# A change to a kernel

A Trainium2 kernel in raw Bass. Each change is traced through the code before it is run; then its result is given, and at the end why.

## The inputs

From the reference program:

~~~python
D_MODEL = 1024
BATCH = 1
SEQ = 1024
DEPTH = 2
DEC_BATCH = 8
DEC_SEQ = 1
PAST_LEN = 4096
PAGE_SIZE = 128
N_META = 16
N_A_LAYERS = DEPTH // 2
N_B_LAYERS = DEPTH - N_A_LAYERS
HG_HEADS = 8
HG_KDIM = 128
HG_VDIM = D_MODEL // HG_HEADS
HG_FDIM = HG_HEADS * HG_KDIM
HG_CHUNK = 64
LB_FLOOR = 1e-30
MLA_HEADS = 8
KV_LORA = 256
Q_LORA = 384
NOPE_DIM = 128
ROPE_DIM = 64
V_DIM = 128
ROPE_THETA = 10000.0
ATTN_SCALE = (NOPE_DIM + ROPE_DIM) ** -0.5
Q_BLOCK = 128
MASK_VALUE = -1e30
D_FF = 4 * D_MODEL
EPS = 1e-6
kernel_name = "yoco_hgrn2_mla_decoder_step"
~~~

The reference program's inputs, by name, type and shape:

~~~text
x_prompt: float32 [1, 1024, 1024]
x_sample: float32 [8, 1, 1024]
state_hgrn: float32 [1, 8, 8, 128, 128]
cache_ckv: float32 [320, 128, 256]
cache_krope: float32 [320, 128, 64]
page_table: int32 [8, 32]
meta_tokens: float32 [16, 1024]
norm_mix: float32 [2, 1024]
norm_mlp: float32 [2, 1024]
norm_final: float32 [1024]
hg_wq: float32 [1, 1024, 1024]
hg_wf: float32 [1, 1024, 1024]
hg_wi: float32 [1, 1024, 1024]
hg_wg: float32 [1, 1024, 1024]
hg_gnorm: float32 [1, 1024]
hg_wo: float32 [1, 1024, 1024]
hg_lower_bounds: float32 [1, 1024]
norm_kv: float32 [1024]
w_dkv: float32 [1024, 256]
kv_norm: float32 [256]
w_kr: float32 [1024, 64]
w_uk: float32 [256, 8, 128]
w_uv: float32 [256, 8, 128]
w_dq: float32 [1, 1024, 384]
q_norm: float32 [1, 384]
w_uq: float32 [1, 384, 8, 192]
w_o: float32 [1, 1024, 1024]
w_up: float32 [2, 1024, 4096]
w_down: float32 [2, 4096, 1024]
~~~

## The kernel

This version passes the check below. Parts that the changes do not touch are left out, as marked.

~~~python
from contextlib import ExitStack
import numpy as np
import concourse.bass as bass
from concourse import mybir
F32 = mybir.dt.float32
F32R = mybir.dt.float32r
I32 = mybir.dt.int32
ALU = mybir.AluOpType
ACT = mybir.ActivationFunctionType
AX = mybir.AxisListType
P = 128
D = 1024
KD = D // P
SEQ, N_META, DEC = 1024, 16, 8
PROMPT = N_META + SEQ
NTOK = PROMPT + DEC
NB = 3
TC = 350
T = NB * TC
NT = -(-NTOK // P)
FULL = PROMPT // P
TAIL = PROMPT - FULL * P
# ... lines 23 to 25 left out
KV, QL, NOPE, ROPE = 256, 384, 128, 64
KC, KQ = KV // P, QL // P
D_FF = 4 * D
# ... lines 29 to 32 left out
ATTN_SCALE = (NOPE + ROPE) ** -0.5
# ... lines 34 to 57 left out
def setup(nc, ctx, dram):
    k = Core()
    k.nc, k.dram = nc, dram
    def sb(name, shape, dt=F32):
        return ctx.enter_context(nc.sbuf_tensor(name, shape, dt))
    def sem(name):
        return ctx.enter_context(nc.semaphore(name))
# ... lines 65 to 69 left out
    k.w_raw = sb("w_raw", [P, 2, WB])
# ... lines 71 to 75 left out
    k.rstd = sb("rstd", [P, T])
    k.ident = sb("ident", [P, P])
    k.ones = sb("ones", [P, P])
    k.eps = sb("eps", [P, 1])
# ... lines 80 to 83 left out
    k.g_back = sb("g_back", [P, KD])
# ... lines 85 to 92 left out
    k.w_split = sem("w_split")
    k.w_used = sem("w_used")
    k.w_hi_done = sem("w_hi_done")
# ... lines 96 to 140 left out
    nc, slot = k.nc, n % 2
    raw, high, low = (w[:, slot, 0:width] for w in (k.w_raw, k.w_hi, k.w_lo))
# ... lines 143 to 148 left out
    slot = n % 2
# ... lines 150 to 152 left out
def split_scaled(k, pool, n, width, gain, count):
    nc, slot = k.nc, n % 2
    raw, high, low = (w[:, slot, 0:KD * width] for w in (k.w_raw, k.w_hi, k.w_lo))
# ... lines 156 to 179 left out
def w_parts(k, slot, width, at=0, m=P):
    return lambda part, t: (k.w_hi if part == "hi" else k.w_lo)[:, slot, t * width + at:t * width + at + m]
def banks(k, slot, m=P):
    return [k.G[0:m, slot, c, 0:TC] for c in range(NB)]
def tile(k, slot, m=P):
# ... lines 185 to 194 left out
def norm_act_root(k, act, width, root, g):
    act.wait_ge(k.g_done, g + 1)
    k.nc.scalar.activation(in3(root), tile(k, g % 2), ACT.Sqrt, bias=k.eps[:, 0:1],
                           scale=1.0 / width).then_inc(k.root_ready, 1)
# ... lines 199 to 230 left out
        last = k.nc.tensor.matmul(k.G[:, g % 2, c, 0:TC], k.ones[:, :], total[:, c * TC:(c + 1) * TC],
                                  start=True, stop=True)
    last.then_inc(k.g_done, 1)
def load_tokens(k):
# ... lines 235 to 237 left out
    with ExitStack() as mem:
        x_in = mem.enter_context(nc.sbuf_tensor("x_in", [P, NT, D], F32))
        table = mem.enter_context(nc.sbuf_tensor("table", [P, DEC], I32))
        quarter = mem.enter_context(nc.sbuf_tensor("quarter", [P, 2, DEC], I32))
        table_in, numbered = passing_sem(k, "table_in"), passing_sem(k, "numbered")
        first, last, consts, ident_in, filled = (passing_sem(k, n) for n in (
            "x_first", "x_last", "consts", "ident_in", "filled"))
        pairs = [(t, min(t + 2, FULL)) for t in range(1, FULL, 2)]
        middle = [passing_sem(k, f"x_middle{j}") for j in range(len(pairs))]
# ... lines 247 to 325 left out
SIDE = 32
# ... lines 327 to 332 left out
EARLY_TILES = (1, 2, 3, 4, 5)
# ... lines 334 to 339 left out
    at, out = 0, {}
# ... lines 341 to 345 left out
def hgrn(k, w_out):
    nc, dr = k.nc, k.dram
    n_early = len(EARLY_HEADS)
    n_tiles = len(EARLY_TILES)
    assert sum(STEPS) == n_early * n_tiles
    w0, g0, m0, sq0, x0, nn0 = k.n_w, k.n_g, k.n_m, k.n_sq, k.n_x, k.n_norm
# ... lines 352 to 364 left out
    with ExitStack() as mem:
        def sb(name, shape, dt=F32):
            return mem.enter_context(nc.sbuf_tensor(name, shape, dt))
# ... lines 368 to 380 left out
        S = sb("S", [P, NT + 1, P])
# ... lines 382 to 388 left out
        total, root, sq = K, Q, qf
# ... lines 390 to 412 left out
        rooted, inverted = sem("rooted"), sem("inverted")
# ... lines 414 to 424 left out
        with nc.Block() as block:
            @block.sync
            def _(sp):
# ... lines 428 to 430 left out
                def store(h):
                    sp.wait_ge(o_ready, h + 1)
                    sp.dma_start(o_scratch[bass.ds(h, 1)].rearrange("o p t -> (o p) t"),
                                 o_head[:, :]).then_inc(o_stored, 16)
# ... lines 435 to 472 left out
            def _(pe):
# ... lines 474 to 586 left out
                def both(h):
                    for slot in range(SLOTS):
                        rec(h, slot)
                        gemm(h + 1, slot)
# ... lines 591 to 646 left out
            def _(act):
# ... lines 648 to 685 left out
                def rec(h, slot):
# ... lines 687 to 749 left out
                    elif slot == 14:
                        b, n = use(h, "sums")
                        act.wait_ge(k.m_done, n + 1)
                        nc.scalar.activation(root_rows, k.M[0:NB * SIDE, b, 0:TC], ACT.Sqrt,
                                             bias=k.eps[0:NB * SIDE, 0:1], scale=1.0 / P).then_inc(k.m_free[b], 1)
                        unit_out(h, "sums")
                        act.sem_inc(rooted, 1)
                def both(h):
                    for slot in range(SLOTS):
                        rec(h, slot)
                        if slot == 3:
                            evac(h, 3)
                        elif slot in (9, 10):
                            evac(h + 1, slot - 9)
# ... lines 764 to 769 left out
                def high(head):
                    src = o_head[:, :] if head >= HEADS - 2 else o_back[:, head, :]
                    if head >= HEADS - 2:
                        act.wait_ge(o_ready, head + 1)
                    else:
                        act.wait_ge(back[head], 16)
                    nc.scalar.activation(x_hi[:, head, :], src, ACT.Copy).then_inc(k.hi_ready, 1)
# ... lines 777 to 788 left out
            def _(dve):
# ... lines 790 to 803 left out
                raw, e, share, rest, floor = (lb[:, :, j] for j in range(5))
# ... lines 805 to 811 left out
                def take(i, j):
                    g = i * 4 + g0 + 1 + j
                    dst = (q_new, f_new, v_new[:, :], z_new[:, :])[j]
                    dve.wait_ge(k.g_done, g + 1)
                    ins = nc.vector.tensor_tensor(in3(dst), tile(k, (g0 + 1 + j) % 2), in3(k.rstd[:, :]),
                                                  ALU.mult)
                    ins.then_inc(k.g_free, 1)
                    dve.wait_ge(k.g_free, g + 1)
                    dve.sem_inc(staged if j == 2 else lin, 1)
# ... lines 821 to 954 left out
                def both(h):
                    for slot in range(SLOTS):
                        rec(h, slot)
                        if slot in LOW_AT:
                            weight_low(h, LOW_AT.index(slot) + 1)
                        if slot == 12:
                            prepare_keys()
                        if slot == 13:
                            prepare_queries()
                        if slot == 3:
                            take(h, 3)
                        elif slot == 5:
                            gate(h, 3)
                        elif slot == 7:
                            take(h + 1, 0)
                        elif slot == 10:
                            take(h + 1, 1)
                            gate(h + 1, 0)
                        elif slot == 11:
                            gate(h + 1, 1)
                            take(h + 1, 2)
# ... lines 976 to 991 left out
                def add(n):
                    add_tile(k, dve, g_out0 + n, (g_out0 + n) % 2, OUT_TILES[n])
                h = HEADS - 1
                adds_after = {3: 0, 7: 1, 10: 2, 13: 3}
                for slot in range(SLOTS):
                    rec(h, slot)
                    if slot == 3:
                        take(h, 3)
                    elif slot == 5:
                        gate(h, 3)
                    for n in LOWS_AT[slot] if slot < len(LOWS_AT) else ():
                        low(n)
# ... lines 1004 to 1014 stand in the diff
REC_LINKS = 32
def free_block(k, pe, g):
    pe.wait_ge(k.g_done, g)
    pe.sem_inc(k.w_used, 1)
def first_product(k, pe, n, g, slot, g_slot, x, x0, nk, width, norm=None):
    if k.w_held:
        pe.sem_inc(k.w_used, 1)
    pe.wait_ge(k.w_split, n + 3)
    pe.wait_ge(k.g_free, g - 1)
    for t in range(nk):
        if norm and t == nk - 1:
            norm()
        pe.wait_ge(k.x_ready, x0 + t + 1)
        last = products(k.nc, banks(k, g_slot), w_parts(k, slot, width), x, (t,), nk)
    last.then_inc(k.g_done, 1)
    k.w_held = True
def block_product(k, pe, n, g, slot, g_slot, x, nk, width, at=(0,), m=P, own=False):
# ... lines 1032 to 1038 left out
        last = products(k.nc, outs, w, x, range(1, nk), nk)
# ... lines 1040 to 1046 left out
GROUP = 4
GROUPS = D_FF // (GROUP * P)
W_GROUP, G_GROUP = 4, 8
HALF = PROMPT // 2 + DEC // 2
QUARTER = HALF // 2
PAIRS = D_FF // (2 * P)
KH = KD // 2
OP_BYTES = KH * HALF * 4
PIECE = KH * P * 4
HALF_BYTES = HALF * 4
HALF_ROOM = -(-HALF_BYTES // 32) * 32
RINGS = 4
# ... lines 1059 to 1072 stand in the diff
        out += [(e, i) for e in last if i < PAIRS]
    return out
def product_order():
    out = []
    for i in range(PAIRS + 1):
        for e, lag in (("P1", 0), ("P4", 1), ("P2", 0), ("P3", 1), ("P6", 0), ("P5", 0), ("P7", 0)):
            if 0 <= i - lag < PAIRS:
                out.append((e, i - lag))
# ... lines 1081 to 1102 stand in the diff
        self.k, self.layer, self.latent_next = k, layer, latent_next
        self.up, self.down = k.dram["w_up"][layer], k.dram["w_down"][layer]
        def sem(name):
            if layer == 0:
                k.mlp_sems[name] = k.lasting_sem("f_" + name)
            return k.mlp_sems[name]
        self.up_done, self.early_out, self.taken, self.quarter, self.squared = (
            sem(n) for n in ("up_done", "early_out", "taken", "quarter", "squared"))
        self.a_stored = [sem(f"a_stored{j}") for j in range(RINGS)]
        self.raw_in = {x: sem("raw_" + x) for x in ("A11", "A12", "A21", "A22")}
        self.summed, self.w_high, self.w_ready = sem("summed"), sem("w_high"), sem("w_ready")
        self.x_exact, self.x_high, self.x_low = sem("x_exact"), sem("x_high"), sem("x_low")
        self.sq_there, self.sq_summed, self.norm_done, self.rooted, self.scaled = (
            sem(n) for n in ("sq_there", "sq_summed", "norm_done", "rooted", "scaled"))
        self.h_kept, self.h_back = sem("h_kept"), [sem(f"h_back{t}") for t in range(KD - 1)]
        self.a_in = [sem(f"a_in{j}") for j in range(GROUP)]
        self.a_hi_there, self.a_ready, self.cleared = sem("a_hi_there"), sem("a_ready"), sem("a_cleared")
        self.w0, self.g0 = k.n_w, k.n_g
# ... lines 1121 to 1127 left out
    def at(self, name, value):
        return value + self.layer * TOTALS[name]
    def place(self, first_at, later_at, tail_at, ua, x_hi, x_lo, g_before):
# ... lines 1131 to 1135 left out
        def at(name, shape, dt, offset):
            return nc.alloc_sbuf_tensor_at(f"{name}_{layer}", shape, dt, offset=offset)
        self.op_hi, self.op_lo, self.op_raw = {}, {}, {}
# ... lines 1139 to 1145 left out
        self.early = {x: at(x, [P, HALF], F32, e_at + n * HALF_ROOM) for n, x in enumerate(("E1", "E2", "E3"))}
        self.ring = [at(f"ring{n}", [P, HALF], F32, e_at + (3 + n) * HALF_ROOM) for n in range(RINGS)]
        assert (3 + RINGS) * HALF_ROOM + 6 * OP_BYTES <= 2 * X_BYTES
        self.sq = at("sq", [P, 2, HALF], F32, tail_at)
        tail = [tail_at + 2 * HALF_BYTES + n * PIECE for n in range(4)]
        raw, hi, lo = k.w_raw_at, k.w_hi_at, k.w_lo_at
# ... lines 1152 to 1154 left out
        self.w_raw, self.w_hi, self.w_lo = ({}, {}), ({}, {}), ({}, {})
# ... lines 1156 to 1166 left out
        self.total = k.rstd[:, 0:2 * HALF].rearrange("p (c n) -> p c n", c=2)
    def both(self, slot):
        if slot == "b":
            return self.k.M[:, :, 0:QUARTER]
        n = {"a1": 2, "a0": 4 * (1 - self.s), "c": 4 * self.s}[slot]
        return self.k.G[:, :, :, :].rearrange("p a b n -> p (a b) n")[:, n:n + 2, 0:QUARTER]
    def bank(self, slot, c):
        return self.both(slot)[:, c, :]
    def residual(self, t):
        return self.k.h[:, t, :]
    def side(self, t, c):
        return self.k.h[:, t, c * HALF:(c + 1) * HALF]
    def gain(self, t):
        return self.k.g_mlp[:, self.layer, t:t + 1]
    def square(self, t):
        return self.ua[:, t % 2, :]
# ... lines 1183 to 1186 left out
    def buffer(self, g):
        return 0 if g == 0 else 2 - g % 2
    def load_raw(self, sp, x, p):
        slot = "S3" if x == "A21" else x
        row, col = int(x[2]) - 1, 2 * p + int(x[1]) - 1
        src = self.up[:, col * P:(col + 1) * P].rearrange("(j two p) n -> p two j n", two=2, p=P)[:, row, :, :]
# ... lines 1193 to 1199 stand in the diff
        f, c = 2 * p + int(x[1]) - 1, int(x[2]) - 1
        sp.dma_start(self.k.kept_a[f, :, c * HALF:(c + 1) * HALF],
                     self.ring[(n - 1) % RINGS][:, :]).then_inc(self.a_stored[(n - 1) % RINGS], 16)
    def load_a(self, sp, g, j, buffer):
        src = self.k.kept_a[bass.ds(g * GROUP + j, 1), :, 0:2 * HALF].rearrange("o p n -> (o p) n")
        sp.dma_start(self.a_raw[buffer][:, j, 0:2 * HALF], src).then_inc(self.a_in[j], 16)
    def load_h(self, sp, t):
        sp.dma_start(self.k.h[:, t, :], self.k.kept_h[t]).then_inc(self.h_back[t], 16)
    def load_down(self, sp, n, g, j):
        load_block(self.k, sp, n, j % 2, GROUP, 2 * P,
                   rows_of(self.down, GROUP, j * 2 * P, 2 * P, g * (GROUP * P)))
    def sp(self, sp, final):
        k, w0, g0 = self.k, self.w0, self.g0
        sp.wait_ge(k.w_split, w0 - 2 + 3)
        for x in ("A11", "A21", "A22", "A12"):
            self.load_raw(sp, x, 0)
        for t in range(KD - 1):
            final(t)
# ... lines 1218 to 1229 stand in the diff
                for x in ("A11", "A21", "A12"):
                    self.load_raw(sp, x, i + 1)
                sp.wait_ge(self.up_done, self.at("up_done", PRODUCT["P4", i - 1]))
                self.load_raw(sp, "A22", i + 1)
            self.store(sp, "C22", i - 1)
            self.store(sp, "C21", i - 1)
            if i == PAIRS - 1:
                sp.wait_ge(self.up_done, self.at("up_done", PRODUCT["P2", i]))
                for j in range(GROUP):
# ... lines 1239 to 1245 left out
        last = PAIRS - 1
# ... lines 1247 to 1268 left out
        with sp.Fori(0, GROUPS // 2 - 1) as i:
# ... lines 1270 to 1272 left out
                step(g, 2 - half)
        self.load_down(sp, self.w_at(GROUPS - 1) + 3, GROUPS - 1, 3)
        if self.latent_next:
            for j in range(2):
                load_block(k, sp, self.w_next + j, j, KD, P, rows_of(k.dram["w_dkv"], KD, j * P, P))
# ... lines 1278 to 1286 stand in the diff
        if self.latent_next:
            split_scaled(k, pool, self.w_next, P, k.g_kv[:, :], k.n_scaled + 1)
    def act(self, act, final):
        k, nc = self.k, self.k.nc
        copy = ACT.Copy
        def high_scaled(x, j, t, c):
            nc.scalar.activation(self.op_hi[x][:, j, :], self.side(t, c), copy,
                                 scale=self.gain(t)).then_inc(self.x_high, 1)
        def exact(x, j, t, c):
            nc.scalar.activation(self.op_raw[x][:, j, :], self.side(t, c), copy,
                                 scale=self.gain(t)).then_inc(self.x_high, 1)
        def high(x, j):
            act.wait_ge(self.x_exact, self.at("x_exact", EXACT_X[x, j]))
            nc.scalar.activation(self.op_hi[x][:, j, :], self.op_raw[x][:, j, :], copy).then_inc(self.x_high, 1)
# ... lines 1301 to 1305 left out
        def weight(x, p):
            if x[0] == "A":
                act.wait_ge(self.raw_in[x], self.at("raw_in", 16 * (p + 1)))
            else:
                act.wait_ge(self.summed, self.at("summed", SUM[x, p]))
            nc.scalar.activation(self.w_hi[p % 2][x][:, :, :], self.w_raw[p % 2][x][:, :, :],
                                 copy).then_inc(self.w_high, 1)
        def early(e, x, p):
            act.wait_ge(self.up_done, self.at("up_done", PRODUCT[x, p]))
            if p > 0:
                act.wait_ge(self.taken, self.at("taken", TAKEN[{"E1": "C11", "E2": "C12", "E3": "C22"}[e], p - 1]))
            dst = self.early[e][:, :].rearrange("p (c n) -> p c n", c=2)
            nc.scalar.activation(dst, self.both(f"a{p % 2}"), copy).then_inc(self.early_out, 1)
        def square(x, p):
            n = QUARTERS[x, p]
            act.wait_ge(self.quarter, self.at("quarter", n))
            ring = self.ring[(n - 1) % RINGS][:, :]
            nc.scalar.activation(ring, ring, ACT.Square).then_inc(self.squared, 1)
        def high_a(g, j, buffer, n):
            act.wait_ge(self.a_in[j], self.at("a_in", n))
# ... lines 1326 to 1381 stand in the diff
            square("C21", i - 1)
            square("C11", i)
            if i + 1 < PAIRS:
                weight("S2", i + 1)
                weight("S1", i + 1)
            square("C12", i - 1)
            early("E2", "P6", i)
            if i + 1 < PAIRS:
                for x in ("S3", "A22", "S4"):
                    weight(x, i + 1)
        for j in range(GROUP):
            high_a(0, j, 0, 16)
        last = PAIRS - 1
# ... lines 1395 to 1409 left out
    def pe(self, pe):
        k, nc, w0, g0, w_at, g_at = self.k, self.k.nc, self.w0, self.g0, self.w_at, self.g_at
        def product(x, p, slot, first=False):
            a, b = OPERANDS[x]
            pe.wait_ge(self.w_ready, self.at("w_ready", WEIGHT[a, p]))
            w = {"hi": self.w_hi[p % 2][a], "lo": self.w_lo[p % 2][a]}
            moving = {"hi": self.op_hi[b], "lo": self.op_lo[b]}
            for j in range(KH):
                if p == 0:
                    pe.wait_ge(self.x_low, self.at("x_low", LOW_X[b, j]))
                for u, v in ORDER:
                    for c in range(2):
                        last = nc.tensor.matmul(self.bank(slot, c), w[u][:, j, :],
                                                moving[v][:, j, c * QUARTER:(c + 1) * QUARTER],
                                                start=(first and j == 0 and (u, v) == ORDER[0]),
# ... lines 1425 to 1435 stand in the diff
            pe.wait_ge(k.m_free[b], k.m_read[b])
# ... lines 1437 to 1453 stand in the diff
            pe.wait_ge(self.early_out, self.at("early_out", EARLY_OUT["E1", i]))
# ... lines 1455 to 1462 stand in the diff
        last = PAIRS - 1
        pe.wait_ge(self.early_out, self.at("early_out", EARLY_OUT["E3", last]))
        product("P4", last, f"a{last % 2}")
        pe.wait_ge(self.taken, self.at("taken", TAKEN["C22", last]))
        product("P3", last, "c")
        def moving(buffer):
            return act_parts(self.a_hi[buffer], self.a_lo[buffer])
        def group(g, buffer):
            pe.wait_ge(self.a_ready, self.at("a_ready", (g + 1) * GROUP))
            for j in range(GROUP):
# ... lines 1473 to 1493 left out
    def dve_tile(self, dve, t, added):
# ... lines 1495 to 1500 left out
        if t % 2 == 0:
            dve.wait_ge(self.x_high, self.at("x_high", HIGH_X["B11", j]))
            nc.vector.scalar_tensor_tensor(out=self.op_lo["B11"][:, j, :], in0=self.side(t, 0), scalar=g,
                                           in1=self.op_hi["B11"][:, j, :], op0=ALU.mult,
                                           op1=ALU.subtract).then_inc(self.x_low, 1)
            dve.wait_ge(self.x_high, self.at("x_high", HIGH_X["Y1", j]))
            raw = self.op_raw["T1"][:, j, :]
            nc.vector.scalar_tensor_tensor(out=raw, in0=self.side(t, 1), scalar=g, in1=raw, op0=ALU.mult,
                                           op1=ALU.subtract).then_inc(self.x_exact, 1)
        else:
            dve.wait_ge(k.g_free, added)
            dve.wait_ge(self.x_exact, self.at("x_exact", EXACT_X["T1", j]))
            nc.vector.scalar_tensor_tensor(out=self.op_raw["T2"][:, j, :], in0=self.side(t, 1), scalar=g,
                                           in1=self.op_raw["T1"][:, j, :], op0=ALU.mult,
                                           op1=ALU.subtract).then_inc(self.x_exact, 1)
            dve.wait_ge(self.x_high, self.at("x_high", HIGH_X["B21", j]))
# ... lines 1517 to 1524 stand in the diff
                ins = nc.vector.tensor_copy(self.total[:, c, :], self.sq[:, c, :])
            else:
# ... lines 1527 to 1542 stand in the diff
            dve.wait_ge(self.up_done, self.at("up_done", PRODUCT["P3", p - 2]))
        if x in ("S2", "S4"):
            dve.wait_ge(self.summed, self.at("summed", SUM[{"S2": "S1", "S4": "S2"}[x], p]))
        out, a, b, op = {"S1": ("S1", "S3", "A22", ALU.add), "S2": ("S2", "S1", "A11", ALU.subtract),
                         "S3": ("S3", "S3", "A11", ALU.subtract), "S4": ("S4", "A12", "S2", ALU.subtract)}[x]
        self.k.nc.vector.tensor_tensor(raw[out][:, :, :], raw[a][:, :, :], raw[b][:, :, :],
                                       op).then_inc(self.summed, 1)
    def dve(self, dve):
        k, nc, g0, g_at, g_last = self.k, self.k.nc, self.g0, self.g_at, self.g_last
        def halves(ap):
            return ap.rearrange("p (c n) -> p c n", c=2)
        def scale(ring, src, c):
# ... lines 1555 to 1611 stand in the diff
                self.sum_weights(dve, "S4", i + 1)
        def clear(buffer):
            nc.vector.memset(self.a_hi[buffer][:, :, 2 * HALF:T].bitcast(F32), 0.0).then_inc(self.cleared, 1)
            nc.vector.memset(self.a_lo[buffer][:, :, 2 * HALF:T].bitcast(F32), 0.0).then_inc(self.cleared, 1)
        def low_a(g, j, buffer):
            dve.wait_ge(self.a_hi_there, self.at("a_hi_there", g * GROUP + j + 1))
            at = slice(0, 2 * HALF)
            nc.vector.tensor_tensor(self.a_lo[buffer][:, j, at], self.a_raw[buffer][:, j, at],
                                    self.a_hi[buffer][:, j, at], ALU.subtract).then_inc(self.a_ready, 1)
        last = PAIRS - 1
# ... lines 1622 to 1627 left out
        def add(g, t):
            dve.wait_ge(k.g_done, g + t + 1)
            h = in3(k.h[:, t, :])
            nc.vector.tensor_tensor(h, h, tile(k, (g0 + t) % 2), ALU.add).then_inc(k.g_free, 1)
# ... lines 1632 to 1653 left out
        if self.latent_next:
            norm = (self.residual, None, self.square, self.x_hi, self.x_lo, k.rstd[:, :], self.sq_next, self.x_next)
# ... lines 1656 to 1665 left out
def alloc_keys(k, mem):
    keys = Keys()
    def sb(name, shape, dt=F32):
        return mem.enter_context(k.nc.sbuf_tensor(name, shape, dt))
# ... lines 1670 to 1684 left out
        last = k.nc.tensor.matmul(k.G[0:ROPE, g[1], c, 0:TC], rot, src[:, c * TC:(c + 1) * TC],
                                  start=True, stop=True)
# ... lines 1687 to 1689 left out
def latents(k, keys):
    nc, dr = k.nc, k.dram
    w0, g0, m0, sq0, x0, nn0 = k.n_w, k.n_g, k.n_m, k.n_sq - KD, k.n_x - KD, k.n_norm
# ... lines 1693 to 1697 left out
    with ExitStack() as mem:
        def sb(name, shape, dt=F32):
            return mem.enter_context(nc.sbuf_tensor(name, shape, dt))
# ... lines 1701 to 1708 left out
        sq = scratch[:, 0:2 * T].rearrange("p (a n) -> p a n", a=2)
        total = scratch[:, 2 * T:3 * T]
# ... lines 1711 to 1716 left out
        with nc.Block() as block:
# ... lines 1718 to 1733 left out
            def _(pool):
                nc.gpsimd.memset(keys.rot[:, :], 0.0).then_inc(cleared, 1)
                for j in range(1, 6):
                    width, gain = ROPE if j == 2 else P, k.g_kv[:, :] if j <= 2 else k.g_mix[:, 1, :]
# ... lines 1738 to 1740 left out
            def _(act):
# ... lines 1742 to 1753 left out
                nc.scalar.activation(in3(total[:, :]), tile(k, (g0 + G_CN) % 2), ACT.Sqrt, bias=k.eps[:, 0:1],
                                     scale=1.0 / KV).then_inc(c_root, 1)
# ... lines 1756 to 1900 left out
def prompt_attention(k, keys, scratch):
    nc, dr = k.nc, k.dram
    w0, sq0, x0 = k.n_w, k.n_sq, k.n_x
# ... lines 1904 to 1921 left out
        for side in between(s):
# ... lines 1923 to 1955 left out
    with ExitStack() as mem:
        def sb(name, shape, dt=F32):
            return mem.enter_context(nc.sbuf_tensor(name, shape, dt))
# ... lines 1959 to 1970 left out
        top, bottom, total, share = (sb("a_" + n, [P, 4]) for n in ("top", "bottom", "total", "share"))
# ... lines 1972 to 1979 left out
        summed, rooted, inverted, back, back_out = (sem(n) for n in ("summed", "rooted", "inverted", "back", "back_out"))
# ... lines 1981 to 1991 left out
        def bank(x):
            n = number[x]
            return flat[:, FIRST_BANKS[n] if n < len(FIRST_BANKS) else FILL_BANK, :]
# ... lines 1995 to 1998 left out
        with nc.Block() as block:
# ... lines 2000 to 2146 left out
            def _(act):
                act.dma_start(causal[:, :], dr["causal"]).then_inc(consts, 16)
                def high(x):
                    kind, h, c = x
                    if h >= 2:
                        act.wait_ge(scored, FULL * (h - 1))
                    if kind == "q":
                        act.wait_ge(piece_out, number[x] + 1)
                        nc.scalar.activation(qn[h % 2]["hi"][:, cols(c)], q32[:, c % 2, :], ACT.Copy).then_inc(hi_there, 1)
                    elif kind == "k":
                        act.wait_ge(piece_done, number[x] + 1)
                        nc.scalar.activation(kn[h % 2]["hi"][:, cols(c, KEY_COLS_1)], bank(x), ACT.Copy).then_inc(hi_there, 1)
# ... lines 2159 to 2164 left out
                def exps(s):
# ... lines 2166 to 2169 left out
                    nc.scalar.activation(prob[:, s % 2, 0:n_keys], slot(s)[:, 0:n_keys], ACT.Exp,
                                         bias=bottom[:, s % 4:s % 4 + 1], scale=ATTN_SCALE,
# ... lines 2172 to 2195 left out
                nc.scalar.activation(root_rows, k.M[0:NB * SIDE, 0, 0:TC], ACT.Sqrt, bias=k.eps[0:NB * SIDE, 0:1],
                                     scale=1.0 / QL).then_inc(rooted, 1)
# ... lines 2198 to 2338 left out
LANE = 32
# ... lines 2340 to 2347 left out
HEAD_ORDER = (2, 3, 4, 5, 6, 7, 0, 1)
# ... lines 2349 to 2353 left out
def sample_attention(k, scratch):
# ... lines 2355 to 2357 left out
    with ExitStack() as mem:
        def sb(name, shape, dt=F32):
            return mem.enter_context(nc.sbuf_tensor(name, shape, dt))
# ... lines 2361 to 2381 left out
        weight = pt[:, :, :].rearrange("p a n -> p (a n)").rearrange("p (c n) -> p c n", n=LANE)
# ... lines 2383 to 2390 left out
        w0, g0 = k.n_w, k.n_g
# ... lines 2392 to 2403 left out
        late = sb("late", [P, TAIL])
# ... lines 2405 to 2429 left out
        S, T_BANK = k.M[:, 0, :], k.M[:, 1, :]
# ... lines 2431 to 2522 left out
                def high(x):
                    act.wait_ge(o_loaded[load_of(x[0])], 16 * len(LOADS[load_of(x[0])]))
                    nc.scalar.activation(hi_o[:, x[0], part(x)], o_in[:, x[0], part(x)], ACT.Copy).then_inc(o_hi_there, 1)
# ... lines 2526 to 2927 left out
def finish(k):
# ... lines 2929 to 2932 left out
    with ExitStack() as mem:
        def sb(name, shape, dt=F32):
            return mem.enter_context(nc.sbuf_tensor(name, shape, dt))
        gain, squares, y = sb("y_gain", [P, D]), sb("y_squares", [P, D]), sb("y", [P, NT, D])
        total, root, inverse = (sb("y_" + n, [P, NT]) for n in ("total", "root", "inverse"))
        stored, y_there, consts, summed, rooted = (k.sem("y_" + n) for n in (
            "stored", "there", "consts", "summed", "rooted"))
        def turned(t):
            return k.G[0:P if t < FULL else LAST, (g0 + t) % 2, 0:2, :]
        def halves(ap):
            return ap.rearrange("p (b n) -> p b n", b=2)
# ... lines 2944 to 2991 left out
def program(nc, dram):
    with ExitStack() as ctx:
# ... lines 2994 to 2997 left out
        with ExitStack() as mem:
# ... lines 2999 to 3001 left out
            mem.enter_context(nc.sbuf_tensor("xg_room", [P, 2 * KD, T], F32R))
# ... lines 3003 to 3051 left out
~~~

## The check

Each version is built for the chip and then run in the instruction-level simulator with its race detector on. The run must end, and the outputs must be finite and agree with the reference within bounds. A version can fail by a data race, a semaphore race, a deadlock, NaN or inf, wrong values, a read of memory that it has not written, or a refusal by the build. The simulator fills memory that was never written with NaN and refuses most reads of bytes that still belong to an earlier tile.

## Change 1, to the kernel above

~~~diff
--- before.py
+++ after.py
@@ -1004,11 +1004,9 @@
                     if slot in adds_after:
                         add(adds_after[slot])
                 low(n_early)
-                for n in range(n_tiles - 1, 2 * n_tiles + 1):
-                    add(n)
+                add(n_tiles - 1)
                 for t in range(KD):
-                    if t >= KD - 2:
-                        add(2 * n_tiles + 1 + t - (KD - 2))
+                    add(n_tiles + t)
                     m.dve_tile(dve, t, FINAL_ADD[t] + g_out0)
                 m.dve(dve)
                 k.n_dve = link.base + link.n
@@ -1059,14 +1057,16 @@
 OPERANDS = {"P1": ("A11", "B11"), "P2": ("A12", "B21"), "P3": ("S4", "B22"), "P4": ("A22", "T4"),
             "P5": ("S1", "T1"), "P6": ("S2", "T2"), "P7": ("S3", "T3")}
 WEIGHTS = ("A11", "A12", "S2", "S1", "S3", "A22", "S4")
-SUMS = ("S1", "S2", "S3", "S4")
+SUMS = ("S1", "S3", "S2", "S4")
 FIRST_X, LATER_X = ("B11", "B21", "T2", "T1"), ("T3", "T4", "B22")
 LAST_WEIGHT_AT = ("A11", "A12", "S2", "S1", "S3", "A22", "S4")
 def counted(*events):
     return {e: n + 1 for n, e in enumerate(events)}
-def in_steps(early, late, middle=(), last=()):
-    out = []
-    for i in range(PAIRS + 1):
+def weight_order(p):
+    return WEIGHTS if p else ("S3", "A22", "A11", "A12", "S2", "S1", "S4")
+def in_steps(early, late, middle=(), last=(), first=()):
+    out = list(first)
+    for i in range(2 if first else 0, PAIRS + 1):
         out += [(e, i - 1) for e in early if i > 0]
         out += [(e, i) for e in middle if i < PAIRS]
         out += [(e, i - 1) for e in late if i > 0]
@@ -1081,22 +1081,24 @@
     return out
 PRODUCT = counted(*product_order())
 EARLY_OUT = counted(*in_steps(("E3",), (), ("E1",), ("E2",)))
-QUARTERS = counted(*in_steps(("C22", "C21"), ("C12",), ("C11",)))
+QUARTERS = counted(*in_steps(("C22", "C21"), ("C12",), ("C11",), first=(
+    ("C11", 0), ("C21", 0), ("C22", 0), ("C12", 0), ("C11", 1))))
 TAKEN = counted(*[e for e in QUARTERS if e[0] != "C21"])
-WEIGHT = counted(*[(x, p) for p in range(PAIRS) for x in WEIGHTS])
+WEIGHT = counted(*[(x, p) for p in range(PAIRS) for x in weight_order(p)])
 SUM = counted(*[(x, p) for p in range(PAIRS) for x in SUMS])
-LOW_X = counted(*[(x, j) for j in range(KH) for x in FIRST_X], *[(x, j) for x in LATER_X for j in range(KH)])
-HIGH_X = counted(*[(x, j) for j in range(KH) for x in ("B11", "Y1", "T1", "B21", "T2")],
-                 *[("Y2", j) for j in range(KH)], *[("T3", j) for j in range(KH)],
+LOW_X = counted(*[(x, j) for j in range(KH) for x in ("B11", "B21", "T1", "T2")], *[(x, j) for x in LATER_X for j in range(KH)])
+HIGH_X = counted(*[(x, j) for j in range(KH - 1) for x in ("B11", "Y1", "T1", "B21", "T2")],
+                 *[(x, KH - 1) for x in ("B11", "Y1", "T1", "B21")], ("Y2", 0), ("Y2", 1), ("T2", KH - 1),
+                 *[("Y2", j) for j in range(2, KH)], *[("T3", j) for j in range(KH)],
                  *[("T4", j) for j in range(KH)], *[("B22", j) for j in range(KH)])
 EXACT_X = counted(*[(x, j) for j in range(KH) for x in ("T1", "T2")], *[("T3", j) for j in range(KH)],
-                  *[("T4a", j) for j in range(KH)], *[("T4", j) for j in range(KH)])
+                  *[(x, j) for j in range(KH) for x in ("T4a", "T4")])
 SQUARE = counted(*[(t, c) for t in range(KD) for c in range(2)])
 TOTALS = {"up_done": len(PRODUCT), "early_out": len(EARLY_OUT), "taken": len(TAKEN), "quarter": len(QUARTERS),
           "squared": len(QUARTERS), "a_stored": 16 * len(QUARTERS) // RINGS, "raw_in": 16 * PAIRS, "summed": len(SUM),
           "w_high": len(WEIGHT), "w_ready": len(WEIGHT), "x_exact": len(EXACT_X), "x_high": len(HIGH_X),
-          "x_low": len(LOW_X), "sq_there": len(SQUARE), "sq_summed": len(SQUARE), "norm_done": 1, "rooted": 2,
-          "scaled": 1, "h_kept": 16 * (KD - 1), "h_back": 16, "a_in": 16 * GROUPS, "a_hi_there": GROUP * GROUPS,
+          "x_low": len(LOW_X), "sq_there": len(SQUARE), "sq_summed": len(SQUARE), "norm_done": 2, "rooted": 2,
+          "scaled": 2, "h_kept": 16 * (KD - 1), "h_back": 16, "a_in": 16 * GROUPS, "a_hi_there": GROUP * GROUPS,
           "a_ready": GROUP * GROUPS, "cleared": 6}
 class Mlp:
     def __init__(self, k, layer, latent_next=False):
@@ -1193,7 +1195,7 @@
         sp.dma_start(self.w_raw[p % 2][slot][:, :, :], src).then_inc(self.raw_in[x], 16)
     def raw_used(self, sp, p):
         sp.wait_ge(self.summed, self.at("summed", SUM["S4", p]))
-        sp.wait_ge(self.w_high, self.at("w_high", WEIGHT["A22", p]))
+        sp.wait_ge(self.w_high, self.at("w_high", WEIGHT["A22" if p else "A12", p]))
     def store(self, sp, x, p):
         n = QUARTERS[x, p]
         sp.wait_ge(self.squared, self.at("squared", n))
@@ -1218,12 +1220,21 @@
             sp.dma_start(k.kept_h[t], k.h[:, t, :]).then_inc(self.h_kept, 16)
         sp.wait_ge(self.h_kept, self.at("h_kept", 16 * (KD - 1)))
         sp.wait_ge(self.x_high, self.at("x_high", HIGH_X["Y2", KH - 1]))
-        sp.wait_ge(self.x_exact, self.at("x_exact", EXACT_X["T4", KH - 1]))
         self.raw_used(sp, 0)
-        for x in ("A11", "A21", "A22", "A12"):
-            self.load_raw(sp, x, 1)
-        self.store(sp, "C11", 0)
-        for i in range(1, PAIRS):
+        for j, names in ((0, ("A11", "A12")), (2, ("A21", "A22"))):
+            sp.wait_ge(self.x_exact, self.at("x_exact", EXACT_X["T4", j]))
+            for x in names:
+                self.load_raw(sp, x, 1)
+        sp.wait_ge(self.up_done, self.at("up_done", PRODUCT["P7", 0]))
+        self.raw_used(sp, 1)
+        for x in ("A11", "A21", "A12"):
+            self.load_raw(sp, x, 2)
+        sp.wait_ge(self.up_done, self.at("up_done", PRODUCT["P4", 0]))
+        self.load_raw(sp, "A22", 2)
+        for x in ("C11", "C21", "C22", "C12"):
+            self.store(sp, x, 0)
+        self.store(sp, "C11", 1)
+        for i in range(2, PAIRS):
             if i + 1 < PAIRS:
                 sp.wait_ge(self.up_done, self.at("up_done", PRODUCT["P7", i - 1]))
                 self.raw_used(sp, i)
@@ -1278,9 +1289,10 @@
     def pool(self, pool):
         k, nc = self.k, self.k.nc
         for p in range(PAIRS):
-            for x in WEIGHTS:
+            for x in weight_order(p):
+                last_use = {"A11": "S2"}.get(x, "S4") if p else {"S3": "S3", "A22": "S3", "A11": "S2"}.get(x, "S4")
                 pool.wait_ge(self.w_high, self.at("w_high", WEIGHT[x, p]))
-                pool.wait_ge(self.summed, self.at("summed", SUM["S3" if x == "A11" else "S4", p]))
+                pool.wait_ge(self.summed, self.at("summed", SUM[last_use, p]))
                 nc.gpsimd.tensor_tensor(self.w_lo[p % 2][x][:, :, :], self.w_raw[p % 2][x][:, :, :],
                                         self.w_hi[p % 2][x][:, :, :], ALU.subtract).then_inc(self.w_ready, 1)
         split_blocks(k, pool, W_GROUP * GROUPS, n0=self.w0)
@@ -1326,56 +1338,75 @@
             at = slice(0, 2 * HALF)
             nc.scalar.activation(self.a_hi[buffer][:, j, at], self.a_raw[buffer][:, j, at],
                                  copy).then_inc(self.a_hi_there, 1)
+        def exact_22(j):
+            exact("B22", j, 2 * j + 1, 1)
+        def root(c):
+            act.wait_ge(self.norm_done, self.at("norm_done", c + 1))
+            nc.scalar.activation(self.sq[:, c, :].rearrange("p (c n) -> p c n", c=2), self.both("b"), ACT.Sqrt,
+                                 bias=k.eps[:, 0:1], scale=1.0 / D).then_inc(self.rooted, 1)
+        last_j = KH - 1
         for j in range(KH):
             even, odd = 2 * j, 2 * j + 1
             final(even)
             high_scaled("B11", j, even, 0)
+            if j == last_j:
+                weight("A11", 0)
+                weight("A12", 0)
             exact("T1", j, even, 0)
+            if j == last_j:
+                weight("S2", 0)
             high("T1", j)
             squares(even)
-            if j == KH - 1:
-                for x in ("A11", "A12", "S2"):
-                    weight(x, 0)
             final(odd)
             high_scaled("B21", j, odd, 0)
+            if j == last_j:
+                exact_22(0)
+                exact_22(1)
             high("T2", j)
+            if j == last_j:
+                early("E1", "P1", 0)
+                exact_22(2)
+                exact_22(3)
+                weight("S1", 0)
             squares(odd)
+            if j == last_j - 1:
+                act.wait_ge(k.w_split, self.w0 + 2)
+                weight("S3", 0)
+                weight("A22", 0)
         for j in range(KH):
-            exact("B22", j, 2 * j + 1, 1)
-        act.wait_ge(k.w_split, self.w0 + 2)
-        weight("S1", 0)
-        early("E1", "P1", 0)
-        high("T3", 0)
-        high("T3", 1)
-        weight("S3", 0)
-        high("T3", 2)
-        high("T3", 3)
-        act.wait_ge(self.norm_done, self.at("norm_done", 1))
-        for c, slot in enumerate(("c", "a1")):
-            nc.scalar.activation(self.sq[:, c, :].rearrange("p (c n) -> p c n", c=2), self.both(slot), ACT.Sqrt,
-                                 bias=k.eps[:, 0:1], scale=1.0 / D).then_inc(self.rooted, 1)
+            high("T3", j)
         early("E2", "P6", 0)
-        for j in range(KH):
-            high("T4", j)
-        weight("A22", 0)
         weight("S4", 0)
+        high("T4", 0)
+        high("T4", 1)
+        weight("A11", 1)
+        weight("A12", 1)
+        early("E3", "P7", 0)
+        root(0)
+        high("T4", 2)
+        high("T4", 3)
+        early("E1", "P1", 1)
+        root(1)
         for j in range(KH):
             nc.scalar.activation(self.op_hi["B22"][:, j, :], self.op_raw["B22"][:, j, :],
                                  copy).then_inc(self.x_high, 1)
-        square("C11", 0)
-        weight("A11", 1)
-        weight("A12", 1)
-        early("E3", "P7", 0)
         for x in WEIGHTS[2:]:
             weight(x, 1)
-        for i in range(1, PAIRS):
-            if i > 1:
-                early("E3", "P7", i - 1)
-                if i + 1 < PAIRS:
-                    weight("A11", i + 1)
+        square("C11", 0)
+        square("C21", 0)
+        early("E2", "P6", 1)
+        square("C22", 0)
+        square("C12", 0)
+        square("C11", 1)
+        for x in WEIGHTS:
+            weight(x, 2)
+        for i in range(2, PAIRS):
+            early("E3", "P7", i - 1)
+            if 2 < i < PAIRS - 1:
+                weight("A11", i + 1)
             early("E1", "P1", i)
             square("C22", i - 1)
-            if i == 1:
+            if i == 2:
                 weight("A11", i + 1)
             if i + 1 < PAIRS:
                 weight("A12", i + 1)
@@ -1425,11 +1456,11 @@
                                                 stop=(j == KH - 1 and (u, v) == ORDER[-1]),
                                                 skip_group_check=not first)
             last.then_inc(self.up_done, 1)
-        def norm():
-            pe.wait_ge(self.sq_summed, self.at("sq_summed", SQUARE[KD - 1, 1]))
-            for n in range(4):
-                last = nc.tensor.matmul(self.bank("a1" if n >= 2 else "c", n % 2), k.ones[:, :],
-                                        k.rstd[:, n * QUARTER:(n + 1) * QUARTER], start=True, stop=True)
+        def norm(c):
+            for n in range(2):
+                at = c * HALF + n * QUARTER
+                last = nc.tensor.matmul(self.bank("b", n), k.ones[:, :], k.rstd[:, at:at + QUARTER],
+                                        start=True, stop=True)
             last.then_inc(self.norm_done, 1)
         pe.wait_ge(k.g_free, g0 - 1)
         for b in range(2):
@@ -1437,17 +1468,24 @@
         product("P1", 0, "a0", True)
         product("P2", 0, "b", True)
         pe.wait_ge(k.g_free, g0)
-        norm()
         for i in range(PAIRS):
             if i > 0:
                 if i == 1:
-                    pe.wait_ge(self.rooted, self.at("rooted", 2))
+                    pe.wait_ge(self.taken, self.at("taken", TAKEN["C11", 0]))
+                    pe.wait_ge(self.sq_summed, self.at("sq_summed", SQUARE[KD - 1, 1]))
+                    norm(0)
                 else:
                     pe.wait_ge(self.quarter, self.at("quarter", QUARTERS["C21", i - 2]))
                 product("P1", i, f"a{i % 2}", True)
+                if i == 1:
+                    pe.wait_ge(self.rooted, self.at("rooted", 1))
+                    norm(1)
                 pe.wait_ge(self.early_out, self.at("early_out", EARLY_OUT["E3", i - 1]))
                 product("P4", i - 1, f"a{(i - 1) % 2}")
-                pe.wait_ge(self.taken, self.at("taken", TAKEN["C11", i - 1]))
+                if i == 1:
+                    pe.wait_ge(self.rooted, self.at("rooted", 2))
+                else:
+                    pe.wait_ge(self.taken, self.at("taken", TAKEN["C11", i - 1]))
                 product("P2", i, "b", True)
                 pe.wait_ge(self.taken, self.at("taken", TAKEN["C22", i - 1]))
                 product("P3", i - 1, "c")
@@ -1455,8 +1493,6 @@
             product("P6", i, f"a{i % 2}")
             if i > 0:
                 pe.wait_ge(self.taken, self.at("taken", TAKEN["C12", i - 1]))
-            else:
-                pe.wait_ge(self.rooted, self.at("rooted", 2))
             product("P5", i, "c", True)
             pe.wait_ge(self.early_out, self.at("early_out", EARLY_OUT["E2", i]))
             product("P7", i, f"a{i % 2}")
@@ -1517,8 +1553,15 @@
             nc.vector.scalar_tensor_tensor(out=self.op_lo["B21"][:, j, :], in0=self.side(t, 0), scalar=g,
                                            in1=self.op_hi["B21"][:, j, :], op0=ALU.mult,
                                            op1=ALU.subtract).then_inc(self.x_low, 1)
-            for x in ("T2", "T1"):
+            for x in ("T1", "T2"):
                 self.low_x(dve, x, j)
+        if t in (KD - 3, KD - 2):
+            for x in SUMS[2 * (t - KD + 3):][:2]:
+                self.sum_weights(dve, x, 0)
+        if t < KD - 1:
+            self.add_squares(dve, t)
+    def add_squares(self, dve, t):
+        nc = self.k.nc
         for c in range(2):
             dve.wait_ge(self.sq_there, self.at("sq_there", SQUARE[t, c]))
             if t == 0:
@@ -1527,16 +1570,13 @@
                 dve.wait_ge(self.sq_summed, self.at("sq_summed", SQUARE[t - 1, c]))
                 ins = nc.vector.tensor_tensor(self.total[:, c, :], self.total[:, c, :], self.sq[:, c, :], ALU.add)
             ins.then_inc(self.sq_summed, 1)
-        if t == KD - 2:
-            for x in SUMS:
-                self.sum_weights(dve, x, 0)
     def low_x(self, dve, x, j):
         dve.wait_ge(self.x_high, self.at("x_high", HIGH_X[x, j]))
         self.k.nc.vector.tensor_tensor(self.op_lo[x][:, j, :], self.op_raw[x][:, j, :], self.op_hi[x][:, j, :],
                                        ALU.subtract).then_inc(self.x_low, 1)
     def sum_weights(self, dve, x, p):
         raw = self.w_raw[p % 2]
-        arrives = {"S1": ("A21", "A22"), "S2": ("A11",), "S3": (), "S4": ("A12",)}[x]
+        arrives = {"S1": ("A21", "A22"), "S2": (), "S3": ("A11",), "S4": ("A12",)}[x]
         for a in arrives:
             dve.wait_ge(self.raw_in[a], self.at("raw_in", 16 * (p + 1)))
         if p > 1 and x == "S4":
@@ -1555,57 +1595,79 @@
             return nc.vector.scalar_tensor_tensor(out=halves(ring), in0=src, scalar=0.0,
                                                   in1=halves(k.rstd[:, c * HALF:(c + 1) * HALF]),
                                                   op0=ALU.max, op1=ALU.mult)
-        def take(x, p):
+        def ring_of(x, p):
+            return self.ring[(QUARTERS[x, p] - 1) % RINGS][:, :]
+        def add_early(x, p):
             n = QUARTERS[x, p]
-            ring, c = self.ring[(n - 1) % RINGS][:, :], int(x[2]) - 1
             if n > RINGS:
                 dve.wait_ge(self.a_stored[(n - 1) % RINGS], self.at("a_stored", 16 * ((n - 1) // RINGS)))
-            if x == "C21":
-                dve.wait_ge(self.up_done, self.at("up_done", PRODUCT["P4", p]))
-                scale(ring, self.both(f"a{p % 2}"), c).then_inc(self.quarter, 1)
-                return
             e, last, slot = {"C11": ("E1", "P2", "b"), "C22": ("E3", "P5", "c"), "C12": ("E2", "P3", "c")}[x]
             dve.wait_ge(self.early_out, self.at("early_out", EARLY_OUT[e, p]))
             dve.wait_ge(self.up_done, self.at("up_done", PRODUCT[last, p]))
-            nc.vector.tensor_tensor(halves(ring), self.both(slot), halves(self.early[e][:, :]),
+            nc.vector.tensor_tensor(halves(ring_of(x, p)), self.both(slot), halves(self.early[e][:, :]),
                                     ALU.add).then_inc(self.taken, 1)
+        def scale_sum(x, p):
             dve.wait_ge(self.taken, self.at("taken", TAKEN[x, p]))
-            scale(ring, halves(ring), c).then_inc(self.quarter, 1)
+            ring = ring_of(x, p)
+            scale(ring, halves(ring), int(x[2]) - 1).then_inc(self.quarter, 1)
+        def take(x, p):
+            n = QUARTERS[x, p]
+            if x == "C21":
+                if n > RINGS:
+                    dve.wait_ge(self.a_stored[(n - 1) % RINGS], self.at("a_stored", 16 * ((n - 1) // RINGS)))
+                dve.wait_ge(self.up_done, self.at("up_done", PRODUCT["P4", p]))
+                scale(ring_of(x, p), self.both(f"a{p % 2}"), 0).then_inc(self.quarter, 1)
+                return
+            add_early(x, p)
+            scale_sum(x, p)
+        def t4(j):
+            raw = self.op_raw["T4"][:, j, :]
+            dve.wait_ge(self.x_exact, self.at("x_exact", EXACT_X["T3", j]))
+            nc.vector.scalar_tensor_tensor(out=raw, in0=self.side(2 * j + 1, 0),
+                                           scalar=self.gain(2 * j + 1), in1=self.op_raw["T3"][:, j, :],
+                                           op0=ALU.mult, op1=ALU.add).then_inc(self.x_exact, 1)
+            dve.wait_ge(self.x_exact, self.at("x_exact", EXACT_X["T4a", j]))
+            nc.vector.scalar_tensor_tensor(out=raw, in0=self.side(2 * j, 0), scalar=k.g_back[:, 2 * j:2 * j + 1],
+                                           in1=raw, op0=ALU.mult, op1=ALU.add).then_inc(self.x_exact, 1)
+        def inverse(c):
+            dve.wait_ge(self.rooted, self.at("rooted", c + 1))
+            nc.vector.reciprocal(self.total[:, c, :], self.sq[:, c, :]).then_inc(self.scaled, 1)
+            dve.wait_ge(self.scaled, self.at("scaled", c + 1))
         for j in range(KH):
             dve.wait_ge(self.x_high, self.at("x_high", HIGH_X["Y2", j]))
             nc.vector.scalar_tensor_tensor(out=self.op_raw["T3"][:, j, :], in0=self.side(2 * j, 1),
                                            scalar=self.gain(2 * j), in1=self.op_raw["B22"][:, j, :],
                                            op0=ALU.mult, op1=ALU.subtract).then_inc(self.x_exact, 1)
-        for j in range(KH):
-            dve.wait_ge(self.x_exact, self.at("x_exact", EXACT_X["T3", j]))
-            nc.vector.scalar_tensor_tensor(out=self.op_raw["T4"][:, j, :], in0=self.side(2 * j + 1, 0),
-                                           scalar=self.gain(2 * j + 1), in1=self.op_raw["T3"][:, j, :],
-                                           op0=ALU.mult, op1=ALU.add).then_inc(self.x_exact, 1)
         dve.wait_ge(k.dve_apart, self.layer + 1)
         for j in range(KH):
-            dve.wait_ge(self.x_exact, self.at("x_exact", EXACT_X["T4a", j]))
-            raw = self.op_raw["T4"][:, j, :]
-            nc.vector.scalar_tensor_tensor(out=raw, in0=self.side(2 * j, 0), scalar=k.g_back[:, 2 * j:2 * j + 1],
-                                           in1=raw, op0=ALU.mult, op1=ALU.add).then_inc(self.x_exact, 1)
+            t4(j)
         for j in range(KH):
             self.low_x(dve, "T3", j)
-        dve.wait_ge(self.rooted, self.at("rooted", 2))
-        nc.vector.reciprocal(self.total, self.sq[:, :, :]).then_inc(self.scaled, 1)
+        self.add_squares(dve, KD - 1)
+        add_early("C11", 0)
         for j in range(KH):
             self.low_x(dve, "T4", j)
-        for x in ("S1", "S2", "S3"):
+        add_early("C22", 0)
+        for x in SUMS:
             self.sum_weights(dve, x, 1)
-        dve.wait_ge(self.scaled, self.at("scaled", 1))
-        take("C11", 0)
-        self.sum_weights(dve, "S4", 1)
         for j in range(KH):
             self.low_x(dve, "B22", j)
-        for i in range(1, PAIRS):
+        inverse(0)
+        scale_sum("C11", 0)
+        take("C21", 0)
+        add_early("C12", 0)
+        inverse(1)
+        scale_sum("C22", 0)
+        scale_sum("C12", 0)
+        take("C11", 1)
+        for x in SUMS:
+            self.sum_weights(dve, x, 2)
+        for i in range(2, PAIRS):
             take("C22", i - 1)
             take("C21", i - 1)
             take("C11", i)
             if i + 1 < PAIRS:
-                for x in ("S1", "S2", "S3"):
+                for x in SUMS[:3]:
                     self.sum_weights(dve, x, i + 1)
             take("C12", i - 1)
             if i + 1 < PAIRS:
~~~

### Trace

1. Hunks in order.
 - hgrn tail: `add(n_tiles - 1)`, then `add(n_tiles + t)` before each `dve_tile`.
 - Tables: `SUMS`, `weight_order`, `in_steps(first=)`, `QUARTERS`, `WEIGHT`, `LOW_X`, `HIGH_X`, `EXACT_X`, `TOTALS` for `norm_done` and `scaled`.
 - `raw_used`: its weight for p=0.
 - SP: loads of pairs 1 and 2 and five stores peeled.
 - Pool: order and `last_use`.
 - Act: order; `root(c)` on slot "b".
 - PE: `norm(c)` on "b" during i=1; the `rooted` wait before P5 goes.
 - `dve_tile`, `sum_weights`, `dve`: sums earlier, last squares later, `take` split.

2. Adds. Old indices were 4, 5..10, then 11 at t=6 and 12 at t=7. New ones are 4, then 5+t for t=0..7, so 5..12. The set is the same, on one in-order engine. `dve_tile` waits `k.g_free, added` with `FINAL_ADD[t]`, whose line is left out. If tile t's final add came later than 5+t, DVE would block itself. The old code needed tiles 0..5 within 5..10 and put 6 and 7 last, which fits tile order. Nothing printed contradicts it.

3. Sums. S1=S3+A22 waits for A21 and A22. S3=S3-A11 then waits for A11. S2=S1-A11 waits `summed` for S1 and inherits the A11 wait. S4 waits S2 and A12. Counts for p=0: S1=1, S3=2, S2=3, S4=4. `SUMS[2*(t-5):][:2]` gives S1,S3 at t=5 and S2,S4 at t=6. Could the pool overwrite a raw still needed, if lo shares its storage? A11 is last read by S2 and waits S2. For p=0, S3 and A22 are last read by S3 and S1, and wait S3. All others wait S4. The values are right.

4. Weight order. Act for p=0 issues S3,A22 (end of j=2), A11,A12,S2,S1 (j=3), then S4, matching `("S3","A22","A11","A12","S2","S1","S4")`. For p=1: A11,A12, then `WEIGHTS[2:]`. For p=2: all of `WEIGHTS`. At i=2 comes A11 for 3. `raw_used(0)` waits A12, count 4, which includes S3, A22 and A11, so no `raw_in` wait is outstanding.

5. x tables. Act at j=3 issues B11, Y1, T1, B21, Y2 0, Y2 1, T2, Y2 2, Y2 3, then T3, T4, B22: equal to `HIGH_X`. DVE lows per j are B11, B21, T1, T2: equal to `LOW_X`. DVE exacts are T3 0..3, then T4a/T4 per j: equal to `EXACT_X`.

6. Quarters. The list gives C11,0=1; C21,0=2; C22,0=3; C12,0=4; C11,1=5; then C22,1=6, C21,1=7, C11,2=8, C12,1=9. DVE increments `quarter` in that order: `scale_sum("C11",0)`, `take("C21",0)`, `scale_sum` of C22 and C12, `take("C11",1)`. `taken` goes C11, C22, C12, C11,1 = 1..4, as filtered. SP stores and Act squares use the same order. C11,1 uses ring 0 and waits `a_stored[0]` at 16, from the store of C11,0. The total is still 4*PAIRS. `EARLY_OUT` is E1 0, E2 0, E3 0, E1 1, E2 1, E3 1, as Act issues them.

7. Norm on "b". P2,0 fills b; `add_early("C11",0)` reads it. PE waits TAKEN C11,0 and the last `sq_summed`, then `norm(0)`; Act `root(0)` waits `norm_done` 1. PE waits `rooted` 1 before `norm(1)`, and `rooted` 2 before P2,1. Every reader of b is ordered. `inverse(0)` writes total side 0 after `rooted` 1, while norm(1) reads side 1 only; `inverse(1)` waits `rooted` 2. Sides: C11 and C21 use c=0, C22 and C12 use c=1, matching inverse order.

8. Does the removed `rooted` wait before P5,0 leave bank "c" open? It guarded only norm's use of c. Now c is first written after `pe.wait_ge(k.g_free, g0)`, so nothing remains to guard.

9. Deadlock, first trips. Act's E1,0 inside j=3 needs P1,0, which needs A11 low (the pool waits S2,0, issued at DVE t=6) and the B11 lows (t=6). DVE t=7 needs T2's high, issued before E1. DVE T3 2 needs Y2 2, after E1; P1,0 needs neither. P7,0 needs E2,0 (after P6,0) and the T3 lows.

10. Next stretch. DVE's T4 lows 2,3 need Act's highs behind `root(0)`, which needs norm(0): PE after P7,0, `taken` 1, and `add_squares(KD-1)`, both ahead on DVE. P1,1 needs pool A11,1, so S2,1 on DVE, reached after `add_early("C22",0)` (E3,0 and P5,0). Neither needs P1,1. B22's highs follow E1,1 and `root(1)`; norm(1) follows P1,1. P3,0 then gets the B22 lows, and C12,0 follows. SP's pair-2 loads need P7,0, S4,1 and A22's high for 1; the store of C11,0 follows, before C11,1 needs its ring. No cycle appears.

11. Could pair-2 loads land on live pair-0 weights? A11, A21 (slot S3) and A12 wait P7,0, after P1, P2 and P7 of pair 0. A22 waits P4,0. S4's sum waits P3,0. S1's sum waits A22's arrival, after P5,0 in product order. These close it.

12. Pair-1 loads now start after T4 0 (A11, A12) and T4 2 (A21, A22), instead of T4 3. Placement lines are left out. If the weights cover h in `LAST_WEIGHT_AT` order as raw/hi pairs of 2048 bytes, A11 and A12 take 0..8192, inside tiles 0 and 1 (8400 bytes); S3 and A22 take 16384..24576, inside tiles 3..5 (to 25200). That fits the waits exactly, and h_kept and Y2 3 are still waited.

13. Pair 0's S3 and A22 highs are written earlier, but `k.w_split, self.w0 + 2` moved with them; S1's high now follows P1,0. S1's raw sum moves from t=6 to t=5, and its address is unseen. E1's early write is safe: P1,0 ends after the last out product, since the Trainium skill states that matmuls start and complete in program order.

14. T4 lows formerly followed `rooted` 2; now they follow `add_early("C11",0)`, which waits P2,0. T4 highs still follow E2,0, hence P6,0. Any overlay that relied on those products stays ordered.

15. Riskiest accesses: pair-1 loads over h, closed by `EXACT_X["T4", j]` under the fitting layout, and S1's earlier raw sum, which no printed line decides. All counters and banks traced agree; the forecast is a pass, with a data race from hidden placement as the main alternative.

Verdict before the run: it passes the check (chance of passing: 77 in 100).

### Result

The version passed the check. It also gave the right result on a Trainium2 chip.

## Why change 1 passed

A near version failed with a data race:

~~~text
RaceCondition: Single-core race (core 0)
WRITE(wS3_hi0_0_281) without proper synchronization with prior op READ(w_raw) which is Pool instruction #65, but this WRITE is only synchronized with Pool instructions through #63.
Prior Instruction I-1021 :  PL TensorTensor wait:S[w_hi_done]>=42 out=[dt.float32r@w_lo_set+1024:[[2048, 128], [1, 1024]]] in=[dt.float32@w_raw_set+1024:[[2048, 128], [1, 1024]], dt.float32r@w_hi_set+1024:[[2048, 128], [1, 1024]]] op=AluOpType.subtract  update:S[w_split]++1
[cut]
~~~

From that version to this one:

~~~diff
--- before.py
+++ after.py
@@ -1368,8 +1368,8 @@
                 exact_22(2)
                 exact_22(3)
-                act.wait_ge(k.w_split, self.w0 + 2)
                 weight("S1", 0)
             squares(odd)
             if j == last_j - 1:
+                act.wait_ge(k.w_split, self.w0 + 2)
                 weight("S3", 0)
                 weight("A22", 0)
@@ -1556,9 +1556,9 @@
             for x in ("T1", "T2"):
                 self.low_x(dve, x, j)
-        if t < KD - 1:
-            self.add_squares(dve, t)
         if t in (KD - 3, KD - 2):
             for x in SUMS[2 * (t - KD + 3):][:2]:
                 self.sum_weights(dve, x, 0)
+        if t < KD - 1:
+            self.add_squares(dve, t)
     def add_squares(self, dve, t):
         nc = self.k.nc
~~~

The easiest break is Act's earlier `weight("S3", 0)`, now issued at `j == last_j - 1`. It writes a high part on memory that the preceding product's weight splits used. The line that keeps it right is `act.wait_ge(k.w_split, self.w0 + 2)`, now directly before it.

The near version left that wait beside `weight("S1", 0)`, after S3 and A22 on the same queue. Its message names the pair: the write to `wS3_hi0_0_281` against Pool instruction #65, a subtract that reads `w_raw` and increments `w_split`; the writer was ordered only through #63. The message supplies the overlap, since the placement lines are left out. Rule, from the message and the code: a write over `w_raw` needs a wait that covers Pool's last read, and a later wait on Act's queue cannot supply it.

The second hunk does not explain that message, but it likely removes a cycle (not run). With `add_squares` before the sums at t=6, DVE would wait for `squares(6)`, issued on Act behind `weight("S2", 0)`, which waits for the S2 sum that DVE had not reached. The body of `squares` is left out. The passing order sums S2 first.

The trace in hindsight. The forecast was right. Step 13 decided it: it saw that the S3 and A22 highs come earlier and that `k.w_split, self.w0 + 2` moved with them, which is the very pair the near run broke. Recounted: A12 is weight 4 in pair 0, C11 of pair 1 is quarter 5 and waits `a_stored[0]` at 16, adds run 4 to 12.

Step 9 leaves a gap: it does not test `add_squares` at t=6 against `weight("S2", 0)`; the order of sums before squares closes it. Steps 2, 12, 13 and 15 rested partly on left-out lines: `FINAL_ADD`, the guessed layout over h, and S1's raw address. The passing run settles those doubts for this program.

To carry over. When a write into reused memory is moved earlier on its queue, check that the wait for the old tenant's last reader moves ahead of it too. When work on two queues is reordered, check each wait against what the other queue has already issued.
